# A change to a kernel

A Trainium2 kernel in raw Bass. Each change is traced through the code before it is run; then its result is given, and at the end why.

## The inputs

From the reference program:

~~~python
D_MODEL = 2048
BATCH = 1
SEQ = 256
DEPTH = 2
CTX_LEN = 256
GRID_W = 64
Q_BLOCK = 128
ROPE_THETA = 10000.0
EPS = 1e-6
GQA_HEADS = 8
GQA_KV_HEADS = 2
GQA_GROUP = GQA_HEADS // GQA_KV_HEADS
GQA_HEAD_DIM = 128
GQA_WIDTH = GQA_HEADS * GQA_HEAD_DIM
MLA_HEADS = 8
MLA_NOPE_DIM = 128
MLA_ROPE_DIM = 64
MLA_QK_DIM = MLA_NOPE_DIM + MLA_ROPE_DIM
MLA_V_DIM = 128
MLA_Q_RANK = 512
MLA_KV_RANK = 512
MLA_WIDTH = MLA_HEADS * MLA_V_DIM
D_MIX = GQA_WIDTH + MLA_WIDTH
IN_SIZES = (GQA_WIDTH, GQA_KV_HEADS * GQA_HEAD_DIM, GQA_KV_HEADS * GQA_HEAD_DIM, GQA_WIDTH,
            MLA_Q_RANK, MLA_KV_RANK, MLA_ROPE_DIM, MLA_WIDTH)
D_IN = GQA_WIDTH + 2 * GQA_KV_HEADS * GQA_HEAD_DIM + GQA_WIDTH + MLA_Q_RANK + MLA_KV_RANK + MLA_ROPE_DIM + MLA_WIDTH
D_POOL = D_MODEL // 2
D_ATTN = D_MODEL // 2
D_MIX_2 = D_POOL + D_ATTN
POOL_WINDOWS = (2, 4, 8, 16)
N_POOL_GROUPS = len(POOL_WINDOWS)
POOL_GROUP = D_POOL // N_POOL_GROUPS
DIFF_HEAD_DIM = 64
ROPE_BASE = 10000.0
def setup_inputs(seed=0):
    out = dict(first_inputs(seed))
    for name, value in second_inputs(seed + 1).items():
        if name != "x":
            out[name + "_2"] = value
    return out
def setup_inputs(seed=0):
    import zlib
    import numpy as np
    out = dict(_drawn_inputs(seed))
    spreads = {}
    factors = {'ctx': 3.554,
     'b_ada': 8.0,
     'norm_g': 8.0,
     'q_gain': 8.0,
     'k_gain': 8.0,
     'cq_gain': 8.0,
     'ckv_gain': 8.0,
     'w_uq': 3.374,
     'norm_w_2': 3.827,
     'pool_scale_2': 5.988,
     'q_norm_w_2': 8.0,
     'k_norm_w_2': 8.0,
     'lambda_q1_2': 3.451,
     'lambda_k1_2': 8.0,
     'lambda_k2_2': 7.483,
     'subln_w_2': 35.187}
    for name, (base, spread) in spreads.items():
        noise = np.random.default_rng([zlib.crc32(name.encode()), seed]).standard_normal(out[name].shape)
        drawn = base * np.exp(spread * noise) if base else spread * noise
        out[name] = __import__('jax').numpy.asarray(drawn.astype(out[name].dtype))
    for name, factor in factors.items():
        out[name] = (out[name] * factor).astype(out[name].dtype)
    return out
~~~

## The kernel

This version passes the check below. Parts that the changes do not touch are left out, as marked.

~~~python
from contextlib import ExitStack
import numpy as np
import concourse.bass as bass
from concourse import mybir
P = 128
D = 2048
KC = D // P
S = 256
T = 2 * S
HEADS = 8
HD = 128
KV_HEADS = 2
GQA_GROUP = HEADS // KV_HEADS
RANK = 512
RC = RANK // P
LAYERS = 4
EPS = 1e-6
GRID_W = 64
WINDOWS = (2, 4, 8, 16)
PAD = 8
SLOT = 1024
RAW = 4
SPL = 2
KS = 4
GF = 256
ADA_UNIT = 2048
ADA_ROWS = 3 * D // P
ADA_BLOCKS = 3 * D // 512
# ... lines 29 to 37 stand in the diff
ADA_ORDER = (0, 4, 1, 5, 2, 6, 3, 7, 8, 9, 10, 11)
F32 = mybir.dt.float32
F32R = mybir.dt.float32r
ALU = mybir.AluOpType
ACT = mybir.ActivationFunctionType
AX = mybir.AxisListType
BY_QUARTER = tuple((j, s) for s in range(4) for j in range(2))
PAIRED = ((0, 0), (1, 0), (0, 1), (1, 1), (0, 2), (0, 3), (1, 2), (1, 3))
IN_TURN = tuple((j, s) for j in range(2) for s in range(4))
LAT = slice(S, T)
ALL = slice(0, T)
def lam_init(layer):
    return 0.8 - 0.6 * float(np.exp(-0.3 * layer))
def plan_phases():
    phases = []
    at = dict.fromkeys(("slot", "group", "fd", "fa", "tfull", "ada", "sq", "ms", "root", "apply", "head", "kroot",
                        "knorm", "att", "qk", "sub", "perm", "step", "xsq", "mod"), 0)
    def add(kind, **kw):
        ph = dict(kind=kind, at=dict(at), **kw)
        phases.append(ph)
        return ph
    def linear(name, layer, pairs, toks, mode, evac, dst, ada=0, sync=False, heads=None, att=None, sub=None,
               ahead=0, off=0, ranks=None, mod=""):
        add("linear", name=name, layer=layer, pairs=pairs, toks=toks, mode=mode, evac=evac, dst=dst, ada=ada,
            sync=sync, heads=heads or {}, att=att, sub=sub, ahead=ahead, off=off, ranks=ranks, mod=mod)
        at["mod"] += sum(map(int, mod))
        at["slot"] += 8 * pairs
        at["group"] += 2 * pairs
        at["ada"] += ada
        at["sq"] += sum(1 for h in range(2 * pairs) if squares(name, h))
        if evac in ("copy", "res"):
            at["fd"] += 2 * pairs
        else:
            at["fa"] += 2 * pairs
            at["tfull"] += 2 * pairs
        if evac == "res":
            at["xsq"] += 2 * pairs - 1
        if sub:
            at["sub"] += HEADS
    def attention(layer, comps, scale, slots, both, wide=False):
        spans = [(q0 + qt * P, nk) for q0, nk in ([(S, T), (0, S)] if both else [(S, T)]) for qt in range(S // P)]
        if wide:
            steps = [(2 * pair + e, q0, nk) for pair in range(HEADS // 2) for q0, nk in spans for e in range(2)]
        else:
            steps = [(h, q0, nk) for h in range(HEADS) for q0, nk in spans]
        a = dict(steps=steps, comps=comps, scale=scale, at0=at["att"], qk0=at["qk"], layer=layer, wide=wide)
        assert wide or len(steps) + 1 <= slots
        at["att"] += len(steps)
        at["qk"] += len(steps) * comps
        return a
    def all_stages(groups):
        return {4 * g + s: (kind, j, s) for g, (kind, j) in groups.items() for s in range(4)}
    add("start")
    add("opening")
    at["step"] += KC
    at["apply"] += KC
    at["ada"] += ADA_FIRST
    for layer in range(LAYERS):
        both = layer % 2 == 0
        toks = ALL if both else LAT
        if layer > 0:
            add("root", layer=layer)
            add("apply", layer=layer, name="ada")
            at["apply"] += KC
        q_heads = {7: ("q", 0, 0), 8: ("q", 1, 0), 9: ("q", 0, 1), 11: ("q", 1, 1), 12: ("q", 2, 0), 14: ("q", 2, 1)}
        if layer < 2:
            beside = 0 if layer == 0 else 1
            vec = (lambda m: m) if layer == 0 else (lambda m: "")
            linear("q", layer, 2, toks, "feat", "copy", "Q", heads=q_heads, ahead=5, ada=2 * beside,
                   mod=vec("0000000011111111"))
            linear("kv", layer, 1, ALL, "kv", "copy", "KV", ada=beside, mod=vec("11111210"), heads=all_stages({0: ("q", 3), 1: ("k", 0)}))
            att = attention(layer, 1, HD ** -0.5, 34, both)
            att["first"] = at["slot"]
            linear("cq", layer, 1, toks, "feat", "copy", "C", att=att, ada=beside, mod=vec("11111111"))
            linear("ckv", layer, 1, ALL, "feat", "copy", "C", att=att, off=2, ada=beside, mod=vec("11111111"))
            linear("g_mla", layer, 2, toks, "feat", "silu", "G", att=att, ada=2 * beside, mod=vec("0111111111111111"))
            add("kr", layer=layer, att=att, mod=vec("10"))
            at["mod"] += sum(map(int, vec("10")))
            at["slot"] += 2
            at["group"] += 1
            at["fd"] += 1
            linear("g_gqa", layer, 2, toks, "feat", "gate", "Q", sync=True, ranks="cq", ada=beside, mod=vec("1111121212111000"))
            def count_ranks():
                at["step"] += RC
                at["ms"] += RC
                at["root"] += 1
                at["apply"] += RC
            count_ranks()
            for name, groups, t, turn in (("cq", [("QN", g, "feat") for g in range(4)]
                                           + [("QR", g, "feat") for g in range(2)], toks, ()),
                                          ("ckv", [("KN", g, "feat") for g in range(4)]
                                           + [("VM", g, "tok") for g in range(4)], ALL,
                                           (("KR", 0), ("QR", 0), ("QR", 1), ("QR", 2), ("QR", 3)))):
                add("short", name=name, layer=layer, toks=t, evac=groups, turn=turn,
                    ranks="ckv" if name == "cq" else None)
                at["slot"] += len(groups)
                at["group"] += len(groups)
                at["fd"] += len(groups)
                at["perm"] += len(turn)
                if name == "cq":
# ... lines 138 to 146 stand in the diff
            att = attention(layer, 2, 64 ** -0.5, 34, both)
            att["first"] = at["slot"]
            linear("pool_v", layer, 2, toks, "feat", "copy", "Q", att=att, mod=vec("0101010101010101"))
            add("mix", layer=layer, att=att)
            at["slot"] += 2
# ... lines 152 to 161 stand in the diff
    assert at["mod"] == KC * len(MOD_BLOCKS), at["mod"]
    phases[-1]["end"] = dict(at)
    return phases
def squares(name, group):
    return name in ("q", "k") or (name == "kv" and group == 0)
def build(nc, dram, out):
    PH = plan_phases()
    SLOTS = PH[-1]["end"]["slot"]
    ctx = ExitStack()
    with ctx:
        cursor = [(nc.sbuf_base + 31) // 32 * 32]
        def place(name, shape, dt=F32, at=None):
            words = int(np.prod(shape[1:]))
            if at is None:
                at = cursor[0]
                cursor[0] += (words * 4 + 31) // 32 * 32
                assert cursor[0] <= nc.sbuf_usable_end, (name, cursor[0])
            return nc.alloc_sbuf_tensor_at(name, shape, dt, offset=at)
        h_base = cursor[0]
        hh = place("h_high", [P, KC, T], F32R)
        hl = place("h_low", [P, KC, T], F32R)
        kn = place("k_nope", [P, HEADS, T], at=h_base)
        vm = place("v_mla", [P, 4, HEADS * HD], at=h_base + 16384)
        qn = place("q_nope", [P, HEADS, T], at=h_base + 32768)
        qr = place("q_rope", [P, 4, T], at=h_base + 49152)
        x_base = cursor[0]
        xT = place("x_residual", [P, KC, T])
        craw = place("c_raw", [P, 2 * RC, T], at=x_base)
        c_low = place("c_low", [P, 2 * RC, T], F32R, at=x_base)
        kb = place("k_gqa", [P, KV_HEADS, T], at=x_base + 16384)
        vb = place("v_gqa", [P, 4, KV_HEADS * HD], at=x_base + 20480)
        cqh = place("c_q_high", [P, RC, T], F32R, at=x_base + 16384)
        krb = place("k_rope", [P, 1, T], at=x_base + 24576)
        k2 = place("k_diff", [P, HEADS, T], at=x_base)
        v2 = place("v_diff", [P, 4, HEADS * HD], at=x_base + 16384)
        Q = place("mix_a", [P, HEADS, T])
        G = place("mix_b", [P, HEADS, T])
        raw = place("w_raw", [P, RAW, SLOT])
        whi = place("w_high", [P, SPL, SLOT], F32R)
        wlo = place("w_low", [P, SPL, SLOT], F32R)
        ada_base = cursor[0]
        ada_w = place("ada_w", [P, 2, ADA_UNIT])
        ckh = place("c_kv_high", [P, RC, T], F32R, at=ada_base)
        tmp = place("tmp", [P, 6, T])
        mod_acc = ada_w[:, 0, :].rearrange("p (c f) -> p c f", c=2)
        mod_w = ada_w[:, 1, :].rearrange("p (b f) -> p b f", b=2)
        ada_row = tmp[:, 5, :]
        sc_in = place("cond", [P, KC, 4])
        sc32 = place("cond_silu", [P, KC, 32])
        adaT = place("ada", [P, LAYERS * ADA_ROWS, 4])
        adaB = place("ada_bias", [P, LAYERS * ADA_ROWS])
        mod_scale = place("mod_scale", [P, KC, 2])
        consts = place("consts", [P, 6, P])
        ONES, ONES64, IDENT = consts[:, 0, :], consts[:, 1, :], consts[:, 2, :]
        PERM_HEADS = (consts[:, 3, :], consts[:, 5, :])
        PERM_MLA = consts[:, 4, :]
        ropeA = place("rope_heads", [P, 2, S])
        ropeB = place("rope_mla", [P, 2, S])
        pool_v = place("pool_values", [P, 2, PAD + S + PAD])
        pool_s = place("pool_sums", [P, 2, PAD + S + PAD])
        pool_edge = place("pool_edge", [P, 4, 2, 2, PAD])
        cols = place("gain_cols", [P, N_COLS])
        sel = place("select", [P, 4])
        lam = place("lambda", [P, 8])
        stat = place("softmax_stats", [P, 8, 4])
        eps_col = place("eps", [P, 1])
        x_ms = place("x_mean_square", [P, 8])
        x_rs = place("x_root", [P, 8])
        q_ms = place("q_mean_square", [P, 64])
        q_rs = place("q_root", [P, 64])
        lamv = pool_s[:, :, :].rearrange("p b n -> p (b n)")[:, 0:512].rearrange("p (a b d) -> p a b d", a=4, b=2)
        M = ctx.enter_context(nc.psum_tensor("products", [P, 4, 512], F32))
        SC = ctx.enter_context(nc.psum_tensor("scores", [P, 2, 512], F32))
        B = ctx.enter_context(nc.psum_tensor("turned", [P, 512], F32))
        AD = ctx.enter_context(nc.psum_tensor("modulation", [P, 512], F32))
        def sem(name):
            return ctx.enter_context(nc.semaphore(name))
        raw_landed = [sem(f"raw_landed{i}") for i in range(RAW)]
        ada_landed = [sem(f"ada_landed{i}") for i in range(ADA_RING)]
        high_done, low_done = sem("high_done"), sem("low_done")
# ... lines 242 to 245 left out
        ada_used, ada_rowed = sem("ada_used"), sem("ada_rowed")
# ... lines 247 to 287 left out
        def columns_ready(layer, parts):
            if layer == 0 and parts == 2:
                return ada_ready, ADA_FIRST
            if (layer, parts - 1) in ADA_SPANS:
                return ada_ready, ADA_FIRST + ADA_SPANS.index((layer, parts - 1)) + 1
            return mod_ready, 2 * MOD_SPANS.index((layer, parts - 1)) + 2
# ... lines 294 to 297 left out
        for ph in PH:
            n = {"linear": 2 * ph.get("pairs", 0), "short": len(ph.get("evac", ())), "kr": 1, "mix": 4}.get(
                ph["kind"], 0)
            for g in range(n):
                if ph["kind"] == "linear" and ph["evac"] not in ("copy", "res"):
# ... lines 303 to 309 left out
        for ph in PH:
            FD_AT[ph["at"]["slot"]] = ph["at"]["fd"]
            if ph["kind"] == "linear" and ph["evac"] == "copy":
# ... lines 313 to 320 left out
        for ph in PH:
            if ph["kind"] != "linear":
                continue
            for k, (kind, j, st) in ph["heads"].items():
# ... lines 325 to 327 left out
        for e, layer in enumerate(sorted(v[0] for v in SWAPS.values())):
            SWAP_DMAS.append(SWAP_DMAS[-1] + (2 if layer < 2 else 8))
        PARTS, n_parts = [], 0
        for ph in PH:
# ... lines 332 to 354 left out
        def unit_place(u):
            if u < OPEN_UNITS:
                r = u % ADA_RING
                place = ada_w[:, r - 4, :] if r >= 4 else \
                    (Q, G)[r // 2][:, 4 * (r % 2):4 * (r % 2) + 4, :].rearrange("p t n -> p (t n)")
# ... lines 360 to 362 left out
        for ph in PH:
            if ph["kind"] not in ("linear", "kr"):
                continue
            if ph.get("ada"):
                BLOCKS_DONE[4 * ph["at"]["ada"]] = ph["at"]["mod"] // KC
            p = ph["at"]["mod"]
            for k, count in enumerate(map(int, ph["mod"])):
# ... lines 370 to 375 left out
        BLOCKS_BY_UNITS = {4 * q + 4: ph["at"]["mod"] // KC for ph in PH if ph.get("ada")
                           for q in range(ph["at"]["ada"], ph["at"]["ada"] + ph["ada"])}
        OUT_FIRST = {ph["at"]["mod"] // KC: ph["at"]["slot"] for ph in PH
                     if ph.get("name") == "out" and ph["layer"] == 0}
        def split_beside(pi, t, split):
            beside = {5: {3: 1, 5: 2, 7: 3, 10: 4, 13: 5}, 3: {3: 1, 7: 2, 11: 3}}[PH[pi + 1]["ahead"]]
            if t in beside:
                split(PH[pi + 1]["at"]["slot"] + beside[t])
        def slot_plan(ph, i):
            if opens(ph, i):
                return BY_QUARTER
            return PAIRED if ph["ahead"] and i == 0 else IN_TURN
# ... lines 388 to 397 left out
            s = slot - ph["att"]["first"]
            return s if s <= len(ph["att"]["steps"]) else None
        def scale_col(a, h, q0, e):
            return (h * 4 + q0 // P) * a["comps"] + e
        @block.sync
        def _(sp):
            ws, was = dram["w_slots"], dram["ada_slots"]
            def slot(n):
                if n >= RAW:
                    sp.wait_ge(slot_used, n - RAW + 1)
                sp.dma_start(raw[:, n % RAW, :], ws[n, :, :]).then_inc(raw_landed[n % RAW], 16)
                if n in SWAPS:
                    swap(*SWAPS[n])
                for p in PIECES.get(n - 1, ()):
                    piece(p)
            def piece(p):
                if p >= 2:
                    sp.wait_ge(mod_used, p - 1)
                if p < 2 or UNITS_DONE[p] > UNITS_DONE[p - 2]:
                    sp.wait_ge(ada_used, UNITS_DONE[p])
                sp.dma_start(mod_w[:, p % 2, :], dram["mod_slots"][p, :, :]).then_inc(mod_landed[p % 2], 16)
            def swap(layer, kind, j, e):
                sp.wait_ge(freed_dve, GROUP_FREED[e])
                if kind == "k":
                    sp.wait_ge(k_normed, KNORMS[e] + 1)
                if e > 0:
                    sp.wait_ge(roped, e)
                buf = {"q": (Q, G), "k": (kb, k2)}[kind][layer // 2]
                half = 64 if layer < 2 else 16
                for p in range(0, P, half):
                    sp.dma_start(swapped[p:p + half, :, :], buf[p ^ half:(p ^ half) + half, 2 * j:2 * j + 2, LAT]
                                 ).then_inc(perm_done, 16)
            def unit(u):
                place, landed, _ = unit_place(u)
                if BLOCKS_DONE.get(u, 0) > 0:
                    sp.wait_ge(mod_col, BLOCKS_DONE[u])
                used = u + 1 - (ADA_RING if u < OPEN_UNITS else 2)
                if used > 0:
                    sp.wait_ge(ada_used, used)
                sp.dma_start(place, was[u, :, :]).then_inc(landed, 16)
            def x_again(layer, c0, c1):
                if layer == 0:
                    sp.dma_start(xT[:, c0:c1, :], dram["x0"][:, c0:c1, :]).then_inc(x_in, 16)
                    return
                sp.dma_start(xT[:, c0:c1, LAT], dram["x_scratch"][:, c0:c1, :]).then_inc(x_in, 16)
                if layer < 3:
                    sp.dma_start(xT[:, c0:c1, 0:S], dram["ctx2"][:, c0:c1, :]).then_inc(x_in, 16)
            for pi, ph in enumerate(PH):
                at = ph["at"]
                if ph["kind"] == "linear":
                    n0, u0 = at["slot"], 4 * at["ada"]
                    def round_(i):
                        if opens(ph, i):
                            sp.dma_start(sc_in[:, :, :], dram["cond"]).then_inc(cond_in, 16)
                            sp.dma_start(consts.ap(), dram["consts"]).then_inc(const_in, 16)
                            sp.dma_start(xT[:, :, :], dram["x0"]).then_inc(x_in, 16)
                            for c in range(4):
                                for half in range(2):
                                    for u in range(8 * c + 4 * half, 8 * c + 4 * half + 4):
                                        unit(u)
                                    if c > 0:
                                        slot(2 * c + half)
                                if c == 0:
                                    slot(0)
                                    slot(1)
                            return
                        for k in range(8):
                            slot(n0 + 8 * i + k)
                            if ph["name"] == "out" and ph["layer"] < 2 and (i, k) == (0, 3):
                                for s in ends.values():
                                    sp.wait_ge(s, pi - 2)
                                if ph["layer"] > 0:
                                    sp.wait_ge(x_out, 16 * ph["layer"])
                                x_again(ph["layer"], 0, KR_CHUNK)
                                x_again(ph["layer"], KR_CHUNK + 1, KC)
                            if ph["name"] == "out" and ph["layer"] < 2 and (i, k) == (0, 4):
                                for s in ends.values():
                                    sp.wait_ge(s, pi - 1)
                                x_again(ph["layer"], KR_CHUNK, KR_CHUNK + 1)
                            if ph["name"] == "attn_g" and (i, k) == (0, 5):
                                sp.wait_ge(o_done, at["att"])
                                sp.wait_ge(x_out, 16 * ph["layer"])
                                x_again(ph["layer"], 0, KC)
                            if ph["name"] == "out" and ph["layer"] == 1 and i == 0 and k == 0:
                                sp.wait_ge(slot_used, n0)
                            if i < ph["ada"] and k in ADA_AFTER:
                                for q in range(4):
                                    if ADA_AFTER[q] == k:
                                        unit(u0 + 4 * i + q)
                    rounds(ph, round_)
                elif ph["kind"] in ("short", "kr", "mix"):
                    for k in range(len(ph["evac"]) if ph["kind"] == "short" else 2):
                        slot(at["slot"] + k)
        @block.gpsimd
        def _(pool):
            own_n = [0]
            def step(ins):
                ins.then_inc(own_pool, 1)
                own_n[0] += 1
            def own():
                pool.wait_ge(own_pool, own_n[0])
            step(nc.gpsimd.memset(pool_v[:, :, :], 0.0))
            for ph in PH:
                if ph.get("name") != "pool_v":
                    continue
                seg = slice(0, 2) if ph["layer"] % 2 == 0 else slice(1, 2)
                pool.wait_ge(table_in, N_TABLES)
                for n_tile, t in enumerate((6, 7, 4, 5, 2, 3, 0, 1)):
                    w = WINDOWS[t // 2]
                    lo = PAD - w // 2
                    v = Q[:, t, :].rearrange("p (s n) -> p s n", s=2)[:, seg, :]
                    pool.wait_ge(freed_dve, 2 + ph["at"]["fd"] + n_tile // 2 + 1)
                    own()
                    step(nc.gpsimd.tensor_copy(pool_v[:, seg, PAD:PAD + S], v))
                    src, dst, width = pool_v, pool_s, 1
                    while width < w:
                        n = S + w - 2 * width
                        own()
                        step(nc.gpsimd.tensor_tensor(dst[:, seg, lo:lo + n], src[:, seg, lo:lo + n],
                                                     src[:, seg, lo + width:lo + width + n], ALU.add))
                        src, dst, width = dst, src, 2 * width
                    own()
                    step(nc.gpsimd.tensor_scalar(dst[:, seg, 0:S], src[:, seg, lo:lo + S], 1.0 / w, None, ALU.mult))
                    own()
                    for side, a in ((0, 0), (1, S - PAD)):
                        e = dst[:, seg, a:a + PAD]
                        step(nc.gpsimd.tensor_tensor(e, e, pool_edge[:, t // 2, seg, side, :], ALU.mult))
                    own()
                    nc.gpsimd.tensor_tensor(v, dst[:, seg, 0:S], v, ALU.subtract).then_inc(pooled, 1)
                    pool.wait_ge(pooled, 8 * (ph["layer"] - 2) + n_tile + 1)
                    nc.gpsimd.memset(pool_v[:, seg, PAD + S:], 0.0)
                    step(nc.gpsimd.memset(pool_v[:, seg, 0:PAD], 0.0))
        @block.scalar
        def _(act):
            own_n = [0]
            def high(n):
                if n >= SLOTS:
                    return
                act.wait_ge(raw_landed[n % RAW], 16 * (n // RAW + 1))
                if n >= SPL:
                    act.wait_ge(slot_used, n - SPL + 1)
                nc.scalar.copy(whi[:, n % SPL, :], raw[:, n % RAW, :]).then_inc(high_done, 1)
            def row_copy(b, units):
                if b > 0:
                    act.wait_ge(ada_col, b)
                if BLOCKS_BY_UNITS.get(units, 0) > 0:
                    act.wait_ge(mod_col, BLOCKS_BY_UNITS[units])
                act.wait_ge(ada_used, units)
                nc.scalar.copy(ada_row, (quad_bank(b) if b < ADA_FIRST else AD)[:, :]).then_inc(ada_rowed, 1)
            def block_row(n):
                if n - 2 not in BLOCK_END:
                    return
                b = BLOCK_END[n - 2]
                units = UNITS_DONE[KC * b]
                act.wait_ge(ada_col, ADA_FIRST + (units - OPEN_UNITS) // 16)
                if b > 0:
                    act.wait_ge(mod_col, b)
                act.wait_ge(mod_sum, b + 1)
                nc.scalar.copy(ada_row, AD[:, :]).then_inc(mod_rowed, 1)
            def mean_and_root(mean, root, src, inv):
                nc.scalar.activation(mean, src, ACT.Identity, scale=inv, bias=eps_col[:, 0:1])
                return nc.scalar.activation(root, src, ACT.Sqrt, scale=inv, bias=eps_col[:, 0:1])
            def take_squares(complete, half, n, count):
                act.wait_ge(slot_used, complete)
                if count > 0:
                    act.wait_ge(sums_done, count)
                    if KNORMS[count]:
# ... lines 565 to 567 left out
            def rank_side(ph, k):
# ... lines 569 to 583 left out
                if k == 3:
                    for t in range(RC):
                        act.wait_ge(scaled, at["apply"] + t + 1)
                        nc.scalar.copy(high_c[:, t, :], raw_c[:, t, :]).then_inc(part_high, 1)
# ... lines 588 to 629 left out
            def head_side(ph, k):
                kind, j, s = ph["heads"].get(k, (None, 0, 0))
# ... lines 632 to 642 left out
            def att_copy(a, s, src, dst, old):
# ... lines 644 to 647 left out
                nc.scalar.copy(dst[:, 0:nk], src[:, 0:nk]).then_inc(pt_done, 1)
# ... lines 649 to 673 left out
            def sub_side(ph, k):
                if not ph["sub"]:
# ... lines 676 to 678 left out
                if k % 2:
                    act.wait_ge(sub_sum, ph["at"]["sub"] + t + 1)
# ... lines 681 to 684 left out
                if ph["at"]["sub"] + t > 0:
                    act.wait_ge(sub_normed, ph["at"]["sub"] + t)
                nc.scalar.activation(tmp[:, 2, 0:w], G[:, t, toks], ACT.Square).then_inc(sub_sq, 1)
# ... lines 688 to 693 left out
            for pi, ph in enumerate(PH):
                at, kind = ph["at"], ph["kind"]
                handed_over(pi, act)
                if kind == "start":
# ... lines 698 to 701 left out
                    for c in range(2):
                        nc.scalar.copy(stat[:, 7, c:c + 1], sc32[:, c, 0:1]).then_inc(freed_act, 1)
# ... lines 704 to 714 left out
                elif kind == "linear":
                    n0, par0 = at["slot"], at["group"] % 2
                    n = ph["toks"].stop - ph["toks"].start
                    def evac(i, j):
# ... lines 719 to 722 left out
                        if ph["evac"] == "res" and ph["layer"] == 1:
# ... lines 724 to 731 left out
                                    act.wait_ge(x_tile, 2 * ph["layer"] + t + 1)
# ... lines 733 to 739 left out
                        if ph["evac"] == "res" and ph["layer"] < LAYERS - 1 and 2 * i + j == 2 * ph["pairs"] - 1:
                            act.wait_ge(x_tile, 2 * ph["layer"] + 1)
                            nc.scalar.activation(tmp[:, 0, :], xT[:, 4 * i + 2, :], ACT.Square).then_inc(x_tile_sq, 1)
                            return
                        if ph["evac"] not in ("silu", "gate"):
# ... lines 745 to 749 left out
                    def round_(i):
# ... lines 751 to 753 left out
                        for k in range(8):
                            if ph["evac"] == "res" and ph["layer"] < LAYERS - 1 and (i, k) == (ph["pairs"] - 1, 6):
                                root_table()
                            if 8 * i + k >= ph["ahead"]:
# ... lines 758 to 785 left out
                elif kind == "ysplit":
                    layer = ph["layer"]
                    for t in range(2 * HEADS):
                        src = (Q if t < HEADS else G)[:, t % HEADS, ph["toks"]]
                        nc.scalar.copy(hh[:, t, ph["toks"]], src).then_inc(y_high, 1)
# ... lines 791 to 793 left out
                elif kind == "store":
                    layer = ph["layer"]
                    act.wait_ge(freed_dve, 2 + at["fd"])
                    act.dma_start(out if layer == LAYERS - 1 else dram["x_scratch"],
# ... lines 798 to 800 left out
            act.wait_ge(x_out, 16 * LAYERS)
        @block.vector
        def _(dve):
# ... lines 804 to 824 left out
            def span_columns(span):
                dve.wait_ge(ada_col, ADA_FIRST + span + 1)
                layer, part = ADA_SPANS[span]
# ... lines 828 to 934 left out
            def lambda_sums():
# ... lines 936 to 938 left out
                nc.vector.reduce_sum(lam[:, 0:4], lamv[:, :, 0, :], AX.X).then_inc(lam_sum, 1)
# ... lines 940 to 982 left out
            def head_side(ph, k):
                if k not in ph["heads"]:
                    return
                kind, j, s = ph["heads"][k]
# ... lines 987 to 989 left out
                buf = {"q": (Q, G), "k": (kb, k2)}[kind][layer // 2]
# ... lines 991 to 1021 left out
            def att_max(a, s, ring):
# ... lines 1023 to 1025 left out
                for c in range(c0, c0 + comps):
                    dve.wait_ge(sc_done, a["qk0"] + c + 1)
                    src = (M if a["wide"] else SC)[:, c % ring, 0:nk]
                    step(nc.vector.reduce_max(stat[:, c % 8, 0:1], src, AX.X))
# ... lines 1030 to 1056 left out
            def att_output(a, s, o):
                h, q0, _ = a["steps"][s]
                dve.wait_ge(o_done, a["at0"] + s + 1)
                if a["wide"]:
                    g = G[:, h, q0:q0 + P]
                    nc.vector.tensor_tensor(g, o, g, ALU.mult).then_inc(o_read, 1)
                else:
                    dst = (Q if a["comps"] == 1 else G)[:, h, q0:q0 + P]
# ... lines 1065 to 1083 left out
            def sub_side(ph, k):
                if not ph["sub"] or k % 2 == 0:
# ... lines 1086 to 1088 left out
                dve.wait_ge(sub_root, ph["at"]["sub"] + t + 1)
# ... lines 1090 to 1092 left out
                g = G[:, t, toks]
                nc.vector.scalar_tensor_tensor(g, g, cols[:, c:c + 1], tmp[:, 2, 0:w], ALU.mult,
                                               ALU.mult).then_inc(sub_normed, 1)
            for pi, ph in enumerate(PH):
# ... lines 1097 to 1130 left out
                elif kind == "linear":
# ... lines 1132 to 1134 left out
                    if ph["evac"] == "res":
# ... lines 1136 to 1139 left out
                    def evac(i, j):
# ... lines 1141 to 1144 left out
                        if ph["evac"] == "copy":
# ... lines 1146 to 1154 left out
                            else:
                                buf = {"Q": Q, "G": G, "KV": kb, "K2": k2, "C": craw}[ph["dst"]]
# ... lines 1157 to 1165 left out
                        elif ph["evac"] == "res":
                            dve.wait_ge(slot_used, complete)
                            xg = xT[:, :, :].rearrange("p (g t) n -> p g t n", t=2)
                            gate = adaT[:, :, :].rearrange("p (g t) c -> p g t c", t=2)
                            base = (layer * ADA_ROWS + 2 * KC) // 2
                            for t in range(2):
                                for st in ((0, 1) if n == T else (1,)):
                                    c = 2 * (layer // 2) + st
                                    x = xg[:, g, t, st * S:(st + 1) * S]
                                    last = nc.vector.scalar_tensor_tensor(
                                        x, ps[:, t, (st * S if n == T else 0):(st * S if n == T else 0) + S],
                                        gate[:, g + base, t, c:c + 1], x, ALU.mult, ALU.add)
                                if g == 2 * ph["pairs"] - 1 and layer < LAYERS - 1:
# ... lines 1179 to 1184 left out
                            if layer < LAYERS - 1 and g < 2 * ph["pairs"] - 1:
# ... lines 1186 to 1205 left out
                        else:
                            dve.wait_ge(freed_act, 2 + at["fa"] + g + 1)
                            if ph["sub"]:
                                dve.wait_ge(sub_normed, at["sub"] + 2 * g + 2)
                            dst = (Q if ph["dst"] == "Q" else G)[:, :, :].rearrange(
# ... lines 1211 to 1216 left out
                    def round_(i):
# ... lines 1218 to 1220 left out
                        for k in range(8):
                            if 8 * i + k >= ph["ahead"]:
# ... lines 1223 to 1300 left out
                elif kind == "ysplit":
                    for t in range(2 * HEADS):
                        src = (Q if t < HEADS else G)[:, t % HEADS, ph["toks"]]
                        dve.wait_ge(y_high, 2 * HEADS * ph["layer"] + t + 1)
                        nc.vector.tensor_tensor(hl[:, t, ph["toks"]], src, hh[:, t, ph["toks"]].bitcast(F32),
                                                ALU.subtract).then_inc(y_low, 1)
# ... lines 1307 to 1310 left out
        def _(pe):
# ... lines 1312 to 1424 left out
            def head_side(ph, k):
                if k not in ph["heads"]:
                    return
                kind, j, s = ph["heads"][k]
# ... lines 1429 to 1431 left out
                buf = {"q": (Q, G), "k": (kb, k2)}[kind][layer // 2]
# ... lines 1433 to 1464 left out
            def att_scores(a, s, ring):
                h, q0, nk = a["steps"][s]
                q = slice(q0, q0 + P)
                for e in range(a["comps"]):
# ... lines 1469 to 1474 left out
                    else:
                        r = slice(64 * e, 64 * e + 64)
                        ins = nc.tensor.matmul(o, G[r, h, q], k2[r, h, 0:nk], start=True, stop=True)
# ... lines 1478 to 1510 left out
            def sub_side(ph, k):
                if not ph["sub"] or k % 2:
                    return
                t, w = k // 2, ph["toks"].stop - ph["toks"].start
                pe.wait_ge(sub_sq, ph["at"]["sub"] + t + 1)
                nc.tensor.matmul(SC[:, 0, 0:w], ONES, tmp[:, 2, 0:w], start=True, stop=True).then_inc(sub_sum, 1)
            for pi, ph in enumerate(PH):
# ... lines 1518 to 1521 left out
                elif kind == "linear":
# ... lines 1523 to 1601 left out
                    if ph["evac"] == "res" and ph["layer"] < LAYERS - 1:
# ... lines 1603 to 1753 left out
    for layer in range(2):
# ... lines 1755 to 1767 left out
    for layer in range(2):
# ... lines 1769 to 1780 left out
def layout(i):
    def tiles(x):
        return np.ascontiguousarray(x.reshape(-1, KC, P).transpose(2, 1, 0))
    ada = np.stack([i["w_ada"][0], i["w_ada"][1], i["w_ada_2"][0], i["w_ada_2"][1]])
    first = ada[0].reshape(4, 4, P, ADA_BLOCKS, 512).transpose(3, 0, 2, 1, 4)[list(ADA_ORDER[:ADA_FIRST])]
    spans = ada.reshape(LAYERS, KC, P, 3, ADA_UNIT).transpose(0, 3, 1, 2, 4)
    spans = [spans[layer, part].reshape(-1, P, ADA_UNIT) for layer, part in ADA_SPANS]
    blocks = ada.reshape(LAYERS, KC, P, 3, 2, MOD_COLS).transpose(0, 3, 4, 1, 2, 5)
    mods = np.concatenate([blocks[b] for b in MOD_BLOCKS])
    ada = np.concatenate([first.reshape(-1, P, ADA_UNIT)] + spans)
# ... lines 1791 to 1819 left out
~~~

## The check

Each version is built for the chip and then run in the instruction-level simulator with its race detector on. The run must end, and the outputs must be finite and agree with the reference within bounds. A version can fail by a data race, a semaphore race, a deadlock, NaN or inf, wrong values, a read of memory that it has not written, or a refusal by the build. The simulator fills memory that was never written with NaN and refuses most reads of bytes that still belong to an earlier tile.

## Change 1, to the kernel above

~~~diff
--- before.py
+++ after.py
@@ -29,9 +29,9 @@
 ADA_FIRST = 8
 ADA_RING = 6
 OPEN_UNITS = 4 * ADA_FIRST
-ADA_SPANS = ((1, 2), (2, 0), (2, 1), (2, 2), (3, 2))
+ADA_SPANS = ((1, 1), (1, 2), (2, 0), (2, 1), (2, 2), (3, 1), (3, 2))
 ADA_QUADS = ADA_FIRST + 4 * len(ADA_SPANS)
-MOD_SPANS = ((0, 2), (1, 0), (1, 1), (3, 0), (3, 1))
+MOD_SPANS = ((0, 2), (1, 0), (3, 0))
 MOD_COLS = 1024
 MOD_BLOCKS = tuple((layer, part, half) for layer, part in MOD_SPANS for half in range(2))
 MOD_TILES = MOD_COLS // P
@@ -138,9 +138,9 @@
                     count_ranks()
             add("attn", layer=layer, att=attention(layer, 1, (HD + 64) ** -0.5, 0, both, True), name="mla")
         else:
-            ada = 2
+            ada = 2 if layer == 2 else 0
             vec = (lambda m: m) if layer == 2 else (lambda m: "")
-            linear("q", layer, 2, toks, "feat", "copy", "G", heads=q_heads, ahead=5, ada=ada)
+            linear("q", layer, 2, toks, "feat", "copy", "G", heads=q_heads, ahead=5, ada=2)
             linear("k", layer, 2, ALL, "feat", "copy", "K2", ada=ada,
                    heads=all_stages({0: ("q", 3), 1: ("k", 0), 2: ("k", 1), 3: ("k", 2)}))
             linear("v", layer, 2, ALL, "tok", "copy", "V2", mod=vec("1121121121111011"), heads=all_stages({0: ("k", 3)}))
@@ -152,10 +152,9 @@
             at["group"] += 4
             at["fd"] += 4
             linear("pool_g", layer, 2, toks, "feat", "gate", "Q", att=att, mod=vec("0101010101010000"))
-            linear("attn_g", layer, 2, toks, "feat", "gate", "G", sync=True, sub=True)
+            linear("attn_g", layer, 2, toks, "feat", "gate", "G", ada=ada, sync=True, sub=True)
         add("ysplit", layer=layer, toks=toks)
-        linear("out", layer, 4, toks, "feat", "res", "X", ada=4 if layer == 1 else 0, ahead=3,
-               mod="00011211211211110112112112112000" if layer in (0, 2) else "")
+        linear("out", layer, 4, toks, "feat", "res", "X", ada=4 if layer < LAYERS - 1 else 0, ahead=3)
         if layer != 1:
             add("store", layer=layer)
     assert at["ada"] == ADA_QUADS, at["ada"]
~~~

### Trace

1. The diff, hunk by hunk.
 - Hunk 1: ADA_SPANS grows from 5 to 7, gaining (1,1) and (3,1). ADA_QUADS becomes 36. MOD_SPANS shrinks from 5 to 3, so MOD_BLOCKS goes from 10 to 6. This shifts the `ada_ready` and `mod_ready` thresholds and the `ada_slots` and `mod_slots` row indices.
 - Hunk 2: in layers 2 and 3, `ada` is 2 or 0. q keeps a literal 2, while k takes `ada`, so layer 3's k loses its units.
 - Hunk 3: `attn_g` gains `ada=ada`, which is two quads in layer 2. `out` gets `ada=4` in layers 0, 1 and 2, and the mod strings of layers 0 and 2 are removed. New units therefore enter `ada_w` during layer 0's out, layer 2's attn_g and layer 2's out. They accumulate in AD and increment `ada_landed` and `ada_used`.

2. Does `assert at["ada"] == ADA_QUADS` hold? The opening gives 8. Layer 0 out adds 4, making 12. Layer 1 adds q 2, kv 1, cq 1, ckv 1, g_mla 2 and g_gqa 1, making 20, and its out makes 24. Layer 2 adds q 2, k 2 and attn_g 2, making 30, and its out makes 34. Layer 3's q makes 36. ADA_QUADS = 8 + 28 = 36, so the assert holds.

3. Does `at["mod"] == KC * len(MOD_BLOCKS)` hold? The right side is 16·6 = 96. Layer 0 gives q 8, kv 8, cq 8, ckv 8, g_mla 15, kr 1 and g_gqa 16, which is 64. Layer 2 gives v 18, pool_v 8 and pool_g 6, which is 32. The total is 96. Layer 0's four blocks are (0,2) and (1,0); layer 2's two are (3,0). The plan is consistent.

4. Is each span finished before it is needed? Span s covers quads 8+4s to 11+4s.
 - Span 0, (1,1): quads 8–11, layer 0 out, before layer 1's apply.
 - Span 1, (1,2): quads 12–15, ending in layer 1's cq, before layer 1's gate.
 - Span 2, (2,0): quads 16–19, ending in g_gqa.
 - Span 3, (2,1): quads 20–23, layer 1 out.
 - Span 4, (2,2): quads 24–27, layer 2's q and k.
 - Span 5, (3,1): quads 28–31, attn_g and the first two out rounds of layer 2.
 - Span 6, (3,2): quads 32–35, the last two out rounds and layer 3's q.
 Each ends before its consumer. `columns_ready(1, 2)` now gives `ada_ready` ≥ 8+0+1 = 9, and `columns_ready(3, 2)` gives 8+5+1 = 14. `layout` stacks units and blocks from the same lists, so the DRAM rows follow.

5. The new loads in layer 0's out: which bytes do they take? `u0 = 4 * at["ada"]` = 4·8 = 32. OPEN_UNITS is 32, so unit 32 is past the opening ring. The return for that case is in left-out lines 360–362. However, `used = u + 1 - (ADA_RING if u < OPEN_UNITS else 2)` describes a ring of two, and the only two-slot unit buffer is `ada_w` [P, 2, 2048], 16,384 bytes per partition. One of units 32 and 33 lands in row 0.
 Row 0 is shared: `ckh = place("c_kv_high", [P, RC, T], F32R, at=ada_base)` is 4·512·4 = 8192 bytes, exactly `ada_w[:, 0, :]`. So that load overwrites the high half of the kv rank.

6. When is `ckh` last read in layer 0? Slots before out are q 16, kv 8, cq 8, ckv 8, g_mla 16, kr 2, g_gqa 16 = 74, then short cq 6 (74–79) and short ckv 8 (80–87). Slots 80–83 feed KN and 84–87 feed VM, both products of the kv rank. `attn` and `ysplit` take no slots, so out has n0 = 88.

7. What does the sync queue wait for before unit 32? `slot(88)` waits `slot_used` ≥ 88-4+1 = 85, which leaves slots 85, 86 and 87 (VM 1–3) possibly still to multiply. `slot(89)` waits for 86, `slot(90)` for 87, and only `slot(91)`, at k = 3, waits for 88. `unit(32)` itself adds two waits. `BLOCKS_DONE[32]` = 64//16 = 4 gives `mod_col` ≥ 4, about blocks whose last pieces belong to g_gqa, ahead of the short phases. `ada_used` ≥ 31 belongs to the opening. Neither speaks of reads of `ckh`.

8. Could another wait stand in front? `for s in ends.values(): sp.wait_ge(s, pi - 2)` runs only at (0, 3), after k = 0, 1 and 2. The line `if ph["name"] == "out" and ph["layer"] == 1 and i == 0 and k == 0: sp.wait_ge(slot_used, n0)` is exactly the missing order, but it is limited to layer 1, formerly the only out with ada units.

9. It depends on `ADA_AFTER`, whose value is not printed. Were its smallest k 3 or more, `slot(n0+3)` would already require `slot_used` ≥ n0, and the layer 1 wait would guard nothing. Its presence points to units at k below 3. The removed mod string agrees: it began "000", keeping pieces, whose accumulator `mod_acc` is also row 0, away from the first three slots.

10. Does anything else order the DMA after the PE reads? The sync queue runs ahead of the tensor queue by up to four slots, so it can issue slot 88 and then the unit while VM 1–3 are outstanding. The Trainium skill says engines run in parallel and are ordered only through semaphores, so queue position gives nothing here. The DMA write into `ckh` and the matmul reads of slots 85–87 are unordered.

11. Remaining places. Layer 2's attn_g: unit 112 waits `BLOCKS_DONE[112]` = 96//16 = 6, so all mod blocks are out of `ada_w` first, and `ckh` is not used in layers 2 and 3. Layer 1 out keeps its wait. Layer 1 q, units 48 onward, refills rows after `ada_used`; `ckh` of layer 0 is long dead. Spans crossing attn_g to out and out to q rest on unprinted PE lines; layer 1's spans already cross phases.

12. Weighing: the counts and the asserts close, so the build should go through. The fault met first is in layer 0's out, where a unit load into `ada_w` row 0 is not ordered after the last ckv products that read `ckh` in the same bytes. The race detector should report it, with wrong values only a timing-dependent second. The residual doubt is `ADA_AFTER` and the unprinted place of unit 32.

Verdict before the run: it fails with a data race (chance of passing: 17 in 100).

### Result

The version failed with a data race.

~~~text
RaceCondition: Single-core race (core 0)
WRITE(ada_w_69) without proper synchronization with prior op READ(c_kv_high_70) which is PE instruction #2682, but this WRITE is only synchronized with PE instructions through #2679. The current op is SDMA packets on HWDGE queue of SP (qSPDynamicHW) engines 0,1,2,3,4,5,6,7,8,9,10,11,12,13,14,15 (#199 on engine 0).
Prior Instruction I-13825 :  PE Matmult out=[dt.float32@products_set+1024:[[2048, 128], [1, 256]]] in=[dt.float32r@w_low_68_set:[[2048, 128], [1, 256]], dt.float32r@c_kv_high_70_set:[[2048, 128], [1, 128]]] start_tensor_calc=False stop_tensor_calc=False tile_size=(128, 128) tile_position=(0, 0) 
Current Instruction I-482 :  SP DMACopy wait:S[ada_used]>=31 out=[dt.float32@ada_w_69_set:[[4096, 128], [1, 2048]]] in=[dt.float32@ada_slots_set+8388608:[[2048, 128], [1, 2048]]] queue=qSPDynamicHW mode=Copy oob_is_err=True cce_op=AluOpType.bypass single_packet=False ant_dge_precooked=True  update:S[ada_landed4]+=16
  F
~~~

## Trying a fix

Steps 7, 8 and 10 found this fault. `ada_used` >= 31 and `ada_landed4` mark unit 32, whose write to `ada_w` is ordered only through PE #2679, while PE #2682 still reads `c_kv_high`. The wait on `slot_used` for `n0` must cover layer 0's out too.

~~~diff
--- before.py
+++ after.py
@@ -478,5 +478,5 @@
                                 sp.wait_ge(x_out, 16 * ph["layer"])
                                 x_again(ph["layer"], 0, KC)
-                            if ph["name"] == "out" and ph["layer"] == 1 and i == 0 and k == 0:
+                            if ph["name"] == "out" and ph["layer"] < 2 and i == 0 and k == 0:
                                 sp.wait_ge(slot_used, n0)
                             if i < ph["ada"] and k in ADA_AFTER:
~~~

After slot 88 is issued, the sync queue waits for `slot_used` >= 88, so slots 80 to 87 have finished reading `c_kv_high` before unit 32 is issued. All those slots were loaded earlier, so the wait can be met, and layer 1 already uses this order. Layers 2 and 3 never use `ckh`. The remaining risk is a fault hidden behind this one, in the new units of `attn_g` or layer 2's out, whose tensor and vector lines are not printed. Chance of passing: 80 in 100.

The patched version passed the check.

The run confirms that the patched version passes, though it was not run on a chip. The patch cures the fault: unit 32 now follows the use of slots 0 to 87. The loads of slots 89 and 90 now also come after `slot_used` >= 88, where their own waits ask for 86 and 87. The units of layer 2's `attn_g` and `out` needed no patch.

## Why change 1 failed

The rule is the one on the Trainium skill's architecture page: engines run in parallel and only semaphores order them, so a load into shared bytes needs a wait that covers another engine's last read of them. Before the change, layer 0's `out` had no units, and layer 1's had the wait for `n0` ahead of them. A chip has the same hole: the load could replace rank values under a running matmul; not run on one.

The trace in hindsight. The forecast was right. Steps 5 to 8 decided it: shared row 0, n0 = 88, 85 reached at `slot(88)`, and the wait limited to layer 1. The recount of slots (74, 80, 88), quads (36) and mod pieces (96) agrees.

Step 10 probably reaches too far in one point: it lets the unit follow slot 88 with the reads of slots 85 to 87 all unordered. The `w_low` operand of the reported read has no offset, which is the row of an even slot if `wlo` is indexed like `whi`. Slot 84 is already covered, so the read most likely belongs to slot 86, and the reads of slot 85 were then ordered already.

Step 9 was an inference from the layer 1 wait and the removed string, because `ADA_AFTER` is not printed, and step 5 left the unit's place to unseen lines. The message settles both: unit 32 goes to offset 0 of `ada_w` with `ada_landed4`, and it is issued too early. Step 11's spans crossing phases rested on unprinted PE lines; the patched version passed with them unchanged.

To carry over. When a phase gains loads into a buffer that shares bytes with another tensor, check that waits, direct or through another engine, put the load after the last use of that tensor in those bytes, and look for a wait limited to the one phase that formerly needed it.
